# A change to a kernel

A Trainium2 kernel in Tile. Each change is traced through the code before it is run; then its result is given, and at the end why.

## The inputs

From the reference program:

~~~python
D_MODEL = 2048
BATCH = 1
SEQ = 256
DEPTH = 1
DEC_BATCH = 8
DEC_SEQ = 4
PAST_LEN = 2048
PAGE_SIZE = 128
N_HEADS = 8
HEAD_DIM = D_MODEL // 16
ATTN_WIDTH = N_HEADS * HEAD_DIM
MOBA_BLOCK = 256
MOBA_TOPK = 3
Q_BLOCK = 16
ROPE_THETA = 500000.0
ROPE_DIM = HEAD_DIM // 4
GMLP_GROUPS = 8
GMLP_CHUNK = 128
GMLP_WIDTH = D_MODEL // 2
GMLP_GROUP_DIM = GMLP_WIDTH // GMLP_GROUPS
IN_WIDTH = 3 * ATTN_WIDTH + 2 * GMLP_WIDTH
FFN_HIDDEN = -(-8 * D_MODEL // (3 * 256)) * 256
PLE_DIM = 256
NORM_EPS = 1e-6
NEG_INF = -1e30
kernel_name = "moba_gmlp_gated_hybrid_step"
_drawn_inputs = setup_inputs
def setup_inputs(seed: int = 0) -> dict:
    key = jax.random.key(seed)
    ks = jax.random.split(key, 32)
    f32 = jnp.float32
    n_pages = PAST_LEN // PAGE_SIZE
    n_used = DEC_BATCH * n_pages
    n_pool = n_used + max(1, n_used // 4)
    def nrm(k, shape, scale):
        return jax.random.normal(k, shape, f32) * scale
    def gain(k, shape):
        return 1.0 + 0.05 * jax.random.normal(k, shape, f32)
    page_table = jax.random.permutation(ks[0], n_pool)[:n_used].reshape(DEC_BATCH, n_pages).astype(jnp.int32)
    return {
        "x_prompt": nrm(ks[1], (BATCH, SEQ, D_MODEL), 1.0),
        "x_sample": nrm(ks[2], (DEC_BATCH, DEC_SEQ, D_MODEL), 1.0),
        "cache_k": nrm(ks[3], (DEPTH, n_pool, PAGE_SIZE, N_HEADS, HEAD_DIM), 1.0),
        "cache_v": nrm(ks[4], (DEPTH, n_pool, PAGE_SIZE, N_HEADS, HEAD_DIM), 1.0),
        "page_table": page_table,
        "p_prompt": nrm(ks[5], (DEPTH, BATCH, SEQ, PLE_DIM), 1.0),
        "p_sample": nrm(ks[6], (DEPTH, DEC_BATCH, DEC_SEQ, PLE_DIM), 1.0),
        "g_pre_mix": gain(ks[7], (DEPTH, D_MODEL)),
        "w_in": nrm(ks[8], (DEPTH, D_MODEL, IN_WIDTH), D_MODEL ** -0.5),
        "g_vnorm": gain(ks[9], (DEPTH, GMLP_WIDTH)),
        "w_spatial": nrm(ks[10], (DEPTH, GMLP_GROUPS, GMLP_CHUNK, GMLP_CHUNK), GMLP_CHUNK ** -0.5),
        "b_spatial": 1.0 + 0.1 * jax.random.normal(ks[11], (DEPTH, GMLP_GROUPS, GMLP_CHUNK), f32),
        "w_a_out": nrm(ks[12], (DEPTH, ATTN_WIDTH, D_MODEL), ATTN_WIDTH ** -0.5),
        "w_b_out": nrm(ks[13], (DEPTH, GMLP_WIDTH, D_MODEL), GMLP_WIDTH ** -0.5),
        "w_gate": nrm(ks[14], (DEPTH, D_MODEL, 2 * D_MODEL), D_MODEL ** -0.5),
        "w_o": nrm(ks[15], (DEPTH, D_MODEL, D_MODEL), D_MODEL ** -0.5),
        "g_post_mix": gain(ks[16], (DEPTH, D_MODEL)),
        "g_pre_ffn": gain(ks[17], (DEPTH, D_MODEL)),
        "w_ffn_in": nrm(ks[18], (DEPTH, D_MODEL, 2 * FFN_HIDDEN), D_MODEL ** -0.5),
        "w_ffn_out": nrm(ks[19], (DEPTH, FFN_HIDDEN, D_MODEL), FFN_HIDDEN ** -0.5),
        "g_post_ffn": gain(ks[20], (DEPTH, D_MODEL)),
        "g_ple": gain(ks[21], (DEPTH, D_MODEL)),
        "w_ple_gate": nrm(ks[22], (DEPTH, D_MODEL, D_MODEL), D_MODEL ** -0.5),
        "w_ple": nrm(ks[23], (DEPTH, PLE_DIM, D_MODEL), PLE_DIM ** -0.5),
    }
def setup_inputs(seed=0):
    import zlib
    import numpy as np
    out = dict(_drawn_inputs(seed))
    spreads = {}
    factors = {'g_ple': 22.71}
    for name, (base, spread) in spreads.items():
        noise = np.random.default_rng([zlib.crc32(name.encode()), seed]).standard_normal(out[name].shape)
        drawn = base * np.exp(spread * noise) if base else spread * noise
        out[name] = __import__('jax').numpy.asarray(drawn.astype(out[name].dtype))
    for name, factor in factors.items():
        out[name] = (out[name] * factor).astype(out[name].dtype)
    return out
~~~

## The kernel

This version passes the check below.

~~~python
from contextlib import ExitStack
import numpy as np
import concourse.bass as bass
import concourse.tile as tile
from concourse import mybir
from concourse._compat import with_exitstack
F32 = mybir.dt.float32
F32R = mybir.dt.float32r
I32 = mybir.dt.int32
AF = mybir.ActivationFunctionType
ALU = mybir.AluOpType
AX = mybir.AxisListType
PSUM = bass.MemoryType.PSUM
D = 2048
KD = D // 128
SEQ = 256
NB = 8
NS = 4
PAST = 2048
PAGE = 128
NPG = PAST // PAGE
H = 8
HD = 128
TOPK = 3
BLK = 256
NBLK = PAST // BLK
NPOOL = 160
FF = 5632
PLE = 256
EPS = 1e-6
NEG = -1e30
T = SEQ + NB * NS
TS = NB * NS
SCALE = HD ** -0.5
GC = 256
QUADS = NPG // 4
WR, BIG, MAIN = 4, 3, 490.0
C_ID, C_G, C_OWN, C_L = 0, 128, 256, 256 + TS * NB
C_PERM = C_L + NBLK * NBLK
C_CAUS, C_COS, C_SIN = 0, 128, 128 + T
C_MIX = C_SIN + T
C_TRI, C_BD, C_R = 0, 128, 128 + NB
C_GM = C_R + TS
def constants():
    i = np.arange(128)
    t = np.arange(TS)
    part, h2, q = i // 8 % 4, i // 4 % 2, i % 4
    head = h2 * 4 + i // 32
    perm = np.zeros((128, C_PERM), np.float32)
    perm[:, C_ID:C_ID + 128] = np.eye(128)
    perm[:, C_G:C_G + 128] = (head[:, None] == head[None, :]) & (q[:, None] == q[None, :])
    for b in range(NB):
        ok = (part[:, None] == 0) & (t[None, :] // NS == b) & (t[None, :] % NS <= q[:, None])
        perm[:, C_OWN + b * TS:C_OWN + (b + 1) * TS] = np.where(ok, 0.0, NEG)
    n = np.arange(NBLK)
    perm[:, C_L:C_L + NBLK * NBLK] = (n[None, :] < n[:, None]).reshape(-1)
    c = np.zeros((128, C_MIX), np.float32)
    c[:, C_CAUS:C_CAUS + 128] = np.where(i[None, :] <= i[:, None], 0.0, NEG)
    m = np.zeros((128, C_GM), np.float32)
    m[:, C_TRI:C_TRI + 128] = (i[:, None] <= i[None, :])
    m[:TS, C_BD:C_BD + NB] = t[:, None] // NS == np.arange(NB)[None, :]
    m[:NS, C_R:C_R + TS] = np.arange(NS)[:, None] == t[None, :] % NS
    half = HD // 8
    e = (np.float32(-2.0) * np.arange(half, dtype=np.float32) / np.float32(2 * half)).astype(np.float32)
    freqs = np.power(np.float32(500000.0), e).astype(np.float32)
    pos = np.concatenate([np.arange(SEQ), PAST + t % NS]).astype(np.float32)
    ang = (pos[None, :] * freqs[:, None]).astype(np.float32)
    c[:2 * half, C_COS:C_COS + T] = np.tile(np.cos(ang), (2, 1))
    c[:2 * half, C_SIN:C_SIN + T] = np.concatenate([-np.sin(ang), np.sin(ang)])
    return perm, c, m
def drain(gen):
    for _ in gen:
        pass
def weave(a, ta, b, tb):
    pa = pb = 0.0
    while a or b:
        if a and (not b or pa * tb <= pb * ta):
            c = next(a, None)
            if c is None:
                a = None
            else:
                pa += c
                yield c
        else:
            c = next(b, None)
            if c is None:
                b = None
            else:
                pb += c
@with_exitstack
def tile_hybrid_step(ctx: ExitStack, tc: tile.TileContext, a: dict, o: list):
    nc = tc.nc
    y_p, y_s, kp_o, vp_o, ks_o, vs_o, gv_o = o
    perm = ctx.enter_context(tc.tile_pool(name="perm", bufs=1, side="left"))
    def pool(name, side):
        st = ExitStack()
        return st.enter_context(tc.tile_pool(name=name, bufs=1, side=side, reuse_waits="tile")), st
    p_h, end_h = pool("p_h", "left")
    p_kv, end_kv = pool("p_kv", "left")
    p_x0, end_x0 = pool("p_x0", "right")
    acc = ctx.enter_context(tc.tile_pool(name="acc", bufs=4, space=PSUM))
    aux = ctx.enter_context(tc.tile_pool(name="aux", bufs=3, space=PSUM))
    long = ctx.enter_context(tc.tile_pool(name="long", bufs=1, space=PSUM))
    cst = perm.tile([128, 128], F32, name="cst")
    nc.sync.dma_start(cst, a["c_perm"][:, :128])
    ident = cst
    x_tok = [p_x0.tile([128, D], F32, name=f"x{j}") for j in range(3)]
    xp = a["x_prompt"].rearrange("b s d -> (b s) d")
    xs = a["x_sample"].rearrange("b s d -> (b s) d")
    srcs = [(xp[0:128], 128), (xp[128:256], 128), (xs, TS)]
    for (src, n), t in zip(srcs, x_tok):
        nc.sync.dma_start(t[:n], src)
    gl = p_x0.tile([88, 128], F32, name="gl")
    for i, name in enumerate(["g_pre_mix", "g_post_mix", "g_pre_ffn", "g_post_ffn", "g_ple"]):
        nc.scalar.dma_start(gl[16 * i:16 * i + 16], a[name].rearrange("l (k p) -> (l k) p", p=128))
    nc.scalar.dma_start(gl[80:88], a["g_vnorm"].rearrange("l (k p) -> (l k) p", p=128))
    pt_sb = p_kv.tile([1, NB * NPG], I32, name="pt_sb")
    nc.scalar.dma_start(pt_sb, a["page_table"].rearrange("b n -> (b n)")[None, :])
    kcst = p_kv.tile([128, C_PERM - 128], F32, name="kcst")
    nc.scalar.dma_start(kcst, a["c_perm"][:, 128:])
    ones_d = perm.tile([128, 128], F32, name="ones_d")
    nc.vector.memset(ones_d, 1.0 / D)
    def bank(shape, name, pool=None, tag=None):
        return (pool or aux).tile(shape, F32, name=name, tag=tag or (pool or aux).name)
    gains = perm.tile([128, 88], F32, name="gains")
    gp = bank([128, 88], "gp")
    nc.tensor.transpose(gp, gl, ident[:88, :88])
    nc.vector.tensor_copy(gains, gp)
    g_pre, g_pm, g_pf, g_pof, g_pl, g_vn = (gains[:, 16 * i:min(16 * i + 16, 88)] for i in range(6))
    def rstd_of(dst, ms):
        nc.vector.tensor_scalar(dst, ms, EPS, None, op0=ALU.add)
        nc.vector.reciprocal(dst, dst)
        nc.scalar.activation(dst, dst, AF.Sqrt)
    hh = p_h.tile([128, KD, T], F32R, name="hh")
    hl = p_h.tile([128, KD, T], F32R, name="hl")
    for j, ((_, n), t) in enumerate(zip(srcs, x_tok)):
        st = p_x0.tile([128, 3], F32, name="st", bufs=3)
        for c in range(2):
            junk = perm.tile([128, 1024], F32, name="junk", tag="wl", bufs=3)
            nc.scalar.activation(junk[:n], t[:n, c * 1024:c * 1024 + 1024], AF.Square, accum_out=st[:n, c:c + 1])
        nc.vector.tensor_tensor(st[:n, 2:3], st[:n, 0:1], st[:n, 1:2], ALU.add)
        nc.vector.tensor_scalar(st[:n, 2:3], st[:n, 2:3], 1.0 / D, None, op0=ALU.mult)
        rstd_of(st[:n, 2:3], st[:n, 2:3])
        nc.vector.tensor_scalar(t[:n], t[:n], st[:n, 2:3], None, op0=ALU.mult)
    for k in range(KD):
        pt = bank([128, T], "pt")
        for j, ((_, n), t) in enumerate(zip(srcs, x_tok)):
            nc.tensor.transpose(pt[:, j * 128:j * 128 + n], t[:n, k * 128:k * 128 + 128], ident[:n, :n])
        nc.scalar.activation(hh[:, k], pt, AF.Copy, scale=g_pre[:, k:k + 1])
        nc.vector.scalar_tensor_tensor(hl[:, k], pt, g_pre[:, k:k + 1], hh[:, k], op0=ALU.mult, op1=ALU.subtract)
    end_x0.close()
    p_a, end_a = pool("p_a", "right")
    cm = p_a.tile([128, C_MIX], F32, name="cm")
    nc.scalar.dma_start(cm, a["c_mix"])
    def product(w, c0, ks, part, done, name):
        accs = [bank([128, T], f"{name}{t}", acc) for t in range(2)]
        n = len(ks)
        for k0 in range(0, n, 4):
            m = min(4, n - k0)
            raw = perm.tile([128, 4, GC], F32, name="wr", bufs=WR)
            r0 = ks[k0] * 128
            nc.sync.dma_start(raw[:, :m], w[r0:r0 + m * 128, c0:c0 + GC].rearrange("(k p) c -> p k c", p=128))
            wh = perm.tile([128, 4, GC], F32R, name="wh", bufs=3)
            wl = perm.tile([128, 4, GC], F32R, name="wl", tag="wl", bufs=3)
            nc.scalar.copy(wh[:, :m], raw[:, :m])
            nc.vector.tensor_tensor(wl[:, :m], raw[:, :m], wh[:, :m], ALU.subtract)
            for i in range(m):
                k = k0 + i
                xh, xl = part(k)
                for t in range(2):
                    c = slice(t * 128, t * 128 + 128)
                    nc.tensor.matmul(accs[t], wh[:, i, c], xh, start=k == 0, stop=False)
                    nc.tensor.matmul(accs[t], wh[:, i, c], xl, start=False, stop=False)
                    nc.tensor.matmul(accs[t], wl[:, i, c], xh, start=False, stop=k == n - 1)
            yield 0.74 * m
        done(accs)
        yield 0.0
    K16, K8 = list(range(16)), list(range(8))
    def hpart(k):
        return hh[:, k], hl[:, k]
    w_in = a["w_in"].rearrange("l k c -> (l k) c")
    w_gate = a["w_gate"].rearrange("l k c -> (l k) c")
    A = p_h.tile([128, H, T], F32, name="A")
    qT = A
    kT = p_a.tile([128, H, T], F32, name="kT")
    v_tok = p_a.tile([128, 2, H * HD], F32, name="v_tok")
    vo = p_kv.tile([TS, H * HD], F32, name="vo")
    cos = cm[:32, C_COS:C_COS + T][:, None, :].to_broadcast([32, 2, T])
    sin = cm[:32, C_SIN:C_SIN + T][:, None, :].to_broadcast([32, 2, T])
    swap = [(i + 16) % 32 for i in range(32)]
    def rope(dst, accs, h):
        for t in range(2):
            nc.scalar.copy(dst[:, h + t], accs[t])
        r = p_a.tile([32, 2, T], F32, name="rope", bufs=1)
        nc.vector.stream_shuffle(r, dst[:32, h:h + 2], swap)
        nc.vector.tensor_tensor(r, r, sin, ALU.mult)
        nc.vector.tensor_tensor(dst[:32, h:h + 2], dst[:32, h:h + 2], cos, ALU.mult)
        nc.vector.tensor_tensor(dst[:32, h:h + 2], dst[:32, h:h + 2], r, ALU.add)
    def to_tokens(src, dst, dst_s):
        pt = bank([128, 3, 128], "tt")
        for j in range(3):
            n = 128 if j < 2 else TS
            nc.tensor.transpose(pt[:n, j], src[:, j * 128:j * 128 + n], ident)
        nc.scalar.copy(dst, pt[:, 0:2])
        nc.vector.tensor_copy(dst_s, pt[:TS, 2])
    def rows(out_p):
        return out_p.rearrange("l b (j p) h d -> p (l b j) (h d)", p=128)
    def q_gen():
        for g in range(4):
            yield from product(w_in, g * GC, K16, hpart, lambda x, g=g: rope(qT, x, 2 * g), "q")
    qs = p_kv.tile([128, H, TS], F32, name="qs")
    ko = p_kv.tile([128, H, TS], F32, name="ko")
    def k_gen():
        def done(x, h):
            rope(kT, x, h)
            c = p_a.tile([128, 2, GC], F32, name="k_tok", bufs=2)
            cs = p_a.tile([TS, GC], F32, name="ks_tok", bufs=2)
            for t in range(2):
                to_tokens(kT[:, h + t], c[:, :, t * 128:t * 128 + 128], cs[:, t * 128:t * 128 + 128])
            nc.gpsimd.dma_start(rows(kp_o)[:, :, h * HD:h * HD + GC], c)
            nc.gpsimd.dma_start(ks_o.rearrange("l b s h d -> (l b s) (h d)")[:, h * HD:h * HD + GC], cs)
        for g in range(4):
            yield from product(w_in, H * HD + g * GC, K16, hpart, lambda x, g=g: done(x, 2 * g), "k")
        nc.gpsimd.tensor_copy(ko, kT[:, :, SEQ:])
    def v_gen():
        def done(x, h):
            for t in range(2):
                vT = p_a.tile([128, T], F32, name="vT", bufs=2)
                nc.scalar.copy(vT, x[t])
                c = slice((h + t) * HD, (h + t) * HD + HD)
                to_tokens(vT, v_tok[:, :, c], vo[:, c])
        for g in range(4):
            yield from product(w_in, 2 * H * HD + g * GC, K16, hpart, lambda x, g=g: done(x, 2 * g), "v")
        nc.gpsimd.dma_start(rows(vp_o), v_tok)
        nc.gpsimd.dma_start(vs_o.rearrange("l b s h d -> (l b s) (h d)"), vo)
    caus = cm[:, C_CAUS:C_CAUS + 128]
    def softmax2(s, n):
        st = p_a.tile([128, 4], F32, name="sm2", bufs=2)
        nc.vector.tensor_reduce(st[:, 0:2], s, axis=AX.X, op=ALU.max)
        nc.vector.tensor_tensor(s, s, st[:, 0:2][:, :, None].to_broadcast([128, 2, n]), ALU.subtract)
        nc.scalar.activation(s, s, AF.Exp)
        nc.vector.tensor_reduce(st[:, 2:4], s, axis=AX.X, op=ALU.add)
        nc.vector.reciprocal(st[:, 2:4], st[:, 2:4])
        nc.vector.tensor_tensor(s, s, st[:, 2:4][:, :, None].to_broadcast([128, 2, n]), ALU.mult)
    def prompt_gen():
        for h in range(0, H, 2):
            p0 = p_a.tile([128, 2, 128], F32, name="p0", bufs=1)
            p1 = p_a.tile([128, 2, 256], F32, name="p1", bufs=1)
            cb = caus[:, None, :].to_broadcast([128, 2, 128])
            s0 = bank([128, 2, 128], "s0")
            s1 = bank([128, 2, 256], "s1")
            for t in range(2):
                nc.tensor.matmul(s0[:, t], qT[:, h + t, 0:128], kT[:, h + t, 0:128], start=True, stop=True)
            for t in range(2):
                nc.tensor.matmul(s1[:, t], qT[:, h + t, 128:256], kT[:, h + t, 0:256], start=True, stop=True)
            nc.vector.scalar_tensor_tensor(p0, s0, SCALE, cb, op0=ALU.mult, op1=ALU.add)
            nc.scalar.activation(p1[:, :, 0:128], s1[:, :, 0:128], AF.Copy, scale=SCALE)
            nc.vector.scalar_tensor_tensor(p1[:, :, 128:256], s1[:, :, 128:256], SCALE, cb, op0=ALU.mult, op1=ALU.add)
            softmax2(p0, 128)
            softmax2(p1, 256)
            yield 2.8
            for t in range(2):
                tp = bank([128, 3, 128], "tp")
                nc.tensor.transpose(tp[:, 0], p0[:, t], ident)
                nc.tensor.transpose(tp[:, 1], p1[:, t, 0:128], ident)
                nc.tensor.transpose(tp[:, 2], p1[:, t, 128:256], ident)
                pT = p_a.tile([128, 3, 128], F32, name="pT", bufs=1)
                nc.vector.tensor_copy(pT, tp)
                ov = bank([128, 256], "ov")
                v0 = v_tok[:, 0, (h + t) * 128:(h + t + 1) * 128]
                v1 = v_tok[:, 1, (h + t) * 128:(h + t + 1) * 128]
                nc.tensor.matmul(ov[:, 0:128], v0, pT[:, 0], start=True, stop=True)
                nc.tensor.matmul(ov[:, 128:256], v0, pT[:, 1], start=True, stop=False)
                nc.tensor.matmul(ov[:, 128:256], v1, pT[:, 2], start=False, stop=True)
                nc.scalar.copy(A[:, h + t, 0:SEQ], ov)
            yield 2.0
    w_b = a["w_b_out"].rearrange("l k c -> (l k) c")
    late = {}
    def gmlp_gen():
        p_bb, late["end_bb"] = pool("p_bb", "right")
        p_g, end_g = pool("p_g", "right")
        late["p_bb"] = p_bb
        gm = p_g.tile([128, C_GM], F32, name="gm")
        nc.sync.dma_start(gm, a["c_gm"])
        wsp = p_g.tile([128, H, 128], F32, name="wsp", tag="vn")
        nc.sync.dma_start(wsp, a["w_spatial"].rearrange("l g t s -> t (l g) s"))
        brow = p_g.tile([H, 128], F32, name="brow")
        nc.sync.dma_start(brow, a["b_spatial"].rearrange("l g t -> (l g) t"))
        wst = p_g.tile([128, H, 128], F32, name="wst")
        tri = gm[:, C_TRI:C_TRI + 128][:, None, :].to_broadcast([128, 4, 128])
        for g in range(0, H, 4):
            tp = bank([128, 4, 128], "wt")
            for t in range(4):
                nc.tensor.transpose(tp[:, t], wsp[:, g + t], ident)
            nc.vector.tensor_tensor(wst[:, g:g + 4], tp, tri, ALU.mult)
        w4 = p_g.tile([NS, H, NS], F32, name="w4")
        nc.vector.tensor_copy(w4, wst[:NS, :, :NS])
        rp = bank([TS, H, NS], "rp")
        nc.tensor.matmul(rp, gm[:NS, C_R:C_R + TS], w4, start=True, stop=True)
        wr = p_g.tile([TS, H, NS], F32, name="w4r")
        nc.vector.tensor_copy(wr, rp)
        bd = p_g.tile([TS, H, NB, NS], F32, name="bd")
        for g in range(H):
            nc.vector.tensor_tensor(bd[:, g], wr[:, g][:, None, :].to_broadcast([TS, NB, NS]),
                                    gm[:TS, C_BD:C_BD + NB][:, :, None].to_broadcast([TS, NB, NS]), ALU.mult)
        bs = p_g.tile([H, NB, NS], F32, name="bs")
        nc.vector.tensor_copy(bs, brow[:, :NS][:, None, :].to_broadcast([H, NB, NS]))
        yield 2.0
        vg = p_bb.tile([128, H, T], F32, name="vg", tag="bb")
        st = p_g.tile([128, T], F32, name="lnst")
        s2 = p_g.tile([128, T], F32, name="lns2")
        def done_vg(x, h):
            for t in range(2):
                nc.scalar.activation(vg[:, h + t], x[t], AF.Gelu_apprx_tanh)
        for g in range(4):
            yield from product(w_in, 3 * H * HD + H * 128 + g * GC, K16, hpart, lambda x, g=g: done_vg(x, 2 * g), "g")
        def mean(src):
            ps = bank([128, T], "lnp")
            nc.tensor.matmul(ps, ones_d, src, start=True, stop=True)
            return ps
        nc.vector.tensor_reduce(st, vg.rearrange("p g t -> p t g"), axis=AX.X, op=ALU.add)
        m = mean(st)
        nc.scalar.mul(st, m, float(D // (H * 128)))
        nc.vector.tensor_tensor(vg, vg, st[:, None, :].to_broadcast([128, H, T]), ALU.subtract)
        for g in range(H):
            sq = p_g.tile([128, T], F32, name="lnsq", bufs=2)
            nc.scalar.activation(s2 if g == 0 else sq, vg[:, g], AF.Square)
            if g:
                nc.vector.tensor_tensor(s2, s2, sq, ALU.add)
        m = mean(s2)
        nc.scalar.mul(s2, m, float(D // (H * 128)))
        rstd_of(s2, s2)
        yield 2.0
        vn = p_g.tile([128, 2, H * 128], F32, name="vn", tag="vn")
        vns = p_g.tile([TS, H * 128], F32, name="vns")
        for g in range(H):
            nc.vector.scalar_tensor_tensor(vg[:, g], vg[:, g], g_vn[:, g:g + 1], s2, op0=ALU.mult, op1=ALU.mult)
            c = slice(g * 128, g * 128 + 128)
            to_tokens(vg[:, g], vn[:, :, c], vns[:, c])
            if g % 2:
                yield 0.8
        nc.gpsimd.dma_start(gv_o.rearrange("l b s c -> (l b s) c"), vns)
        bb = p_bb.tile([128, 2, H, T], F32R, name="bhl", tag="bb")
        late["bb"] = bb
        def sel(g):
            return ident[:H, g:g + 1].to_broadcast([H, 128])
        def done_u(x, h):
            for t in range(2):
                g = h + t
                u = p_g.tile([128, T], F32, name="u", bufs=2)
                nc.scalar.activation(u, x[t], AF.Gelu_apprx_tanh)
                sp = bank([128, T], "sp")
                for c in range(2):
                    cs = slice(c * 128, c * 128 + 128)
                    nc.tensor.matmul(sp[:, cs], vn[:, c, g * 128:g * 128 + 128], wst[:, g], start=True, stop=False)
                    nc.tensor.matmul(sp[:, cs], sel(g), brow, start=False, stop=True)
                nc.tensor.matmul(sp[:, SEQ:], vns[:, g * 128:g * 128 + 128], bd[:, g].rearrange("p b s -> p (b s)"),
                                 start=True, stop=False)
                nc.tensor.matmul(sp[:, SEQ:], sel(g), bs.rearrange("p b s -> p (b s)"), start=False, stop=True)
                nc.vector.tensor_tensor(u, u, sp, ALU.mult)
                nc.scalar.copy(bb[:, 0, g], u)
                nc.vector.tensor_tensor(bb[:, 1, g], u, bb[:, 0, g], ALU.subtract)
        for g in range(4):
            yield from product(w_in, 3 * H * HD + g * GC, K16, hpart, lambda x, g=g: done_u(x, 2 * g), "u")
        end_g.close()
    def gate_gen():
        p_t, late["end_t"] = pool("p_t", "right")
        late["p_t"] = p_t
        tb = p_t.tile([128, KD, T], F32, name="tb")
        bb = late["bb"]
        def done_b(x, g):
            for t in range(2):
                nc.scalar.copy(tb[:, 2 * g + t], x[t])
        def done_g(x, g):
            for t in range(2):
                m = 2 * g + t
                sg = p_t.tile([128, T], F32, name="sg", bufs=4)
                nc.scalar.activation(sg, x[t], AF.Sigmoid)
                nc.vector.tensor_tensor(tb[:, m], tb[:, m], sg, ALU.mult)
        def done_a(x, g):
            for t in range(2):
                nc.scalar.activation(ta[:, 2 * g + t], x[t], AF.Sigmoid)
        for g in range(8):
            yield from product(w_b, g * GC, K8, lambda k: (bb[:, 0, k], bb[:, 1, k]), lambda x, g=g: done_b(x, g), "b")
        ta = late["p_bb"].tile([128, KD, T], F32, name="ta", tag="bb")
        late["ta"], late["tb"] = ta, tb
        for g in range(8):
            yield from product(w_gate, D + g * GC, K16, hpart, lambda x, g=g: done_g(x, g), "gb")
        for g in range(8):
            yield from product(w_gate, g * GC, K16, hpart, lambda x, g=g: done_a(x, g), "ga")
    def main_gen():
        yield from v_gen()
        yield from prompt_gen()
        end_a.close()
        yield from gmlp_gen()
        yield from gate_gen()
    ck = a["cache_k"].rearrange("l n p h d -> (l n) p (h d)")
    cv = a["cache_v"].rearrange("l n p h d -> (l n) p (h d)")
    same = kcst[:, C_G - 128:C_G]
    own = kcst[:, C_OWN - 128:C_OWN - 128 + NB * TS].rearrange("p (b t) -> p b t", t=TS)
    before = kcst[:, C_L - 128:C_L - 128 + NBLK * NBLK].rearrange("p (n m) -> p n m", m=NBLK)
    inv = p_kv.tile([128, NB], F32, name="inv")
    qr = p_kv.tile([128, 4, H, TS], F32, name="qr")
    qb = [p_kv.tile([128, 32, 32], F32, name=f"qb{i}") for i in range(2)]
    qo = [p_kv.tile([128, H, 32], F32, name=f"qo{i}") for i in range(2)]
    mx = [p_kv.tile([128, 32], F32, name=f"mx{i}") for i in range(2)]
    P = [None] * NB
    issued = []
    def page_loads(src, b, t, dsts):
        with ExitStack() as st:
            if len(issued) >= 4:
                st.enter_context(tc.issue_after(issued[-4].ins))
            r = nc.sync.value_load(pt_sb[0:1, b * NPG + t:b * NPG + t + 1], min_val=0, max_val=NPOOL - 1)
        pg = src[bass.ds(r, 1)]
        for dst, view in dsts:
            d = nc.sync.dma_start(dst, view(pg))
        issued.append(d)
    def q_parts():
        for t in qb + qo + mx:
            nc.gpsimd.memset(t, 0.0)
        spread = p_kv.tile([128, 4, 4, 32], F32, name="spread", tag="page", bufs=3)
        nc.vector.tensor_copy(spread, ident.rearrange("p (d i) -> p d i", i=32)[:, :, None, :].to_broadcast([128, 4, 4, 32]))
        for half in range(2):
            ps = bank([128, 2, H, TS], "qrp")
            for i in range(2):
                dq = 2 * half + i
                nc.tensor.matmul(ps[:, i], spread[:, dq].rearrange("p a i -> p (a i)"),
                                 qs, start=True, stop=True)
            nc.scalar.copy(qr[:, 2 * half:2 * half + 2], ps)
    def pages(s):
        return s[:, :PAST // 4].rearrange("p (n j t) -> p n t j", t=4, j=32)
    def scores(b):
        Q = qb[b % 2].rearrange("p (h d g) c -> p h d g c", h=2, d=4)
        for part in range(4):
            r = slice(32 * part, 32 * part + 32)
            for h2 in range(2):
                c = 8 * part + 4 * h2
                nc.gpsimd.tensor_copy(Q[r, h2, :, :, c:c + 4], qr[r, :, 4 * h2:4 * h2 + 4, b * NS:b * NS + NS])
        sp = bank([128, NPG, 32], "scores", long)
        for quad in range(QUADS):
            kt = [p_kv.tile([128, 4, 512], F32, name="kt", tag="big", bufs=BIG) for _ in range(2)]
            for t in range(4):
                raw = p_kv.tile([128, H * HD], F32, name="page", bufs=3)
                page_loads(ck, b, 4 * quad + t, [(raw, lambda pg: pg.rearrange("o p c -> (o p) c"))])
                for h2 in range(2):
                    nc.vector.transpose(kt[h2][:, t], raw[:, 512 * h2:512 * h2 + 512])
                if t < 3:
                    yield 1.0
            for h2 in range(2):
                for dq in range(4):
                    for g in range(4):
                        nc.tensor.matmul(sp[32 * g:32 * g + 32, 4 * quad:4 * quad + 4], Q[:, h2, dq, g],
                                         kt[h2][:, :, 128 * g + 32 * dq:128 * g + 32 * dq + 32],
                                         start=h2 == 0 and dq == 0, stop=h2 == 1 and dq == 3)
            yield 1.0
        P[b] = p_kv.tile([128, PAST // 4 + TS], F32, name=f"P{b}")
        nc.scalar.activation(pages(P[b]), sp.rearrange("p (n t) j -> p n t j", t=4), AF.Copy, scale=SCALE)
    def softmax(b):
        s = P[b]
        w = qo[b % 2].rearrange("p (h g) c -> p h g c", h=2)
        q4 = qs[:, :, b * NS:b * NS + NS].rearrange("p (h g) q -> p h g q", h=2)
        for h2 in range(2):
            nc.gpsimd.tensor_copy(w[:, h2, :, 4 * h2:4 * h2 + 4], q4[:, h2])
        op = bank([128, TS], "own")
        for h2 in range(2):
            for g in range(4):
                nc.tensor.matmul(op[32 * g:32 * g + 32], w[:, h2, g], ko[:, 4 * h2 + g], start=h2 == 0, stop=h2 == 1)
        so = s[:, PAST // 4:]
        nc.vector.scalar_tensor_tensor(so, op, SCALE, own[:, b], op0=ALU.mult, op1=ALU.add)
        gp = p_kv.tile([128, QUADS, 4], F32, name="gpage", bufs=2)
        nc.vector.tensor_reduce(gp, pages(s), axis=AX.X, op=ALU.add)
        g = p_kv.tile([128, NBLK], F32, name="gate", bufs=2)
        nc.vector.tensor_reduce(g, gp.rearrange("p n (u v) -> p (n u) v", v=2), axis=AX.X, op=ALU.add)
        gs = bank([128, NBLK], "gsum")
        nc.tensor.matmul(gs, same, g, start=True, stop=True)
        nc.vector.tensor_copy(g, gs)
        gn = g[:, :, None].to_broadcast([128, NBLK, NBLK])
        gm = g[:, None, :].to_broadcast([128, NBLK, NBLK])
        gt = p_kv.tile([128, NBLK, NBLK], F32, name="gt")
        ge = p_kv.tile([128, NBLK, NBLK], F32, name="ge")
        nc.vector.tensor_tensor(gt, gm, gn, ALU.is_gt)
        nc.vector.tensor_tensor(ge, gm, gn, ALU.is_equal)
        nc.vector.tensor_tensor(ge, ge, before, ALU.mult)
        nc.vector.tensor_tensor(gt, gt, ge, ALU.add)
        pen = p_kv.tile([128, NBLK], F32, name="pen", bufs=2)
        nc.vector.tensor_reduce(pen, gt, axis=AX.X, op=ALU.add)
        nc.vector.tensor_scalar(gp.rearrange("p n (u v) -> p (n u) v", v=2), pen[:, :, None].to_broadcast([128, NBLK, 2]),
                                float(TOPK) - 0.5, NEG, op0=ALU.is_gt, op1=ALU.mult)
        nc.vector.tensor_tensor(pages(s), pages(s), gp[:, :, :, None].to_broadcast([128, QUADS, 4, 32]), ALU.add)
        m = mx[b % 2]
        nc.vector.tensor_reduce(m[:, 0:1], s, axis=AX.X, op=ALU.max)
        mt = p_kv.tile([128, 32], F32, name="mt", bufs=2)
        nc.vector.transpose(mt, m)
        mr = p_kv.tile([128, 8], F32, name="mr", bufs=2)
        nc.vector.tensor_reduce(mr, mt.rearrange("p (a k) -> p k a", k=8), axis=AX.X, op=ALU.max)
        nc.vector.tensor_scalar(mt.rearrange("p (a k) -> p a k", k=8), mr[:, None, :].to_broadcast([128, 4, 8]),
                                -1.0, None, op0=ALU.mult)
        nm = p_kv.tile([128, 32], F32, name="nm", bufs=2)
        nc.vector.transpose(nm, mt)
        rs = p_kv.tile([128, 1], F32, name="rs", bufs=2)
        nc.scalar.activation(s, s, AF.Exp, bias=nm[:, 0:1], accum_out=rs)
        rp = bank([128, 1], "rsum")
        nc.tensor.matmul(rp, same, rs, start=True, stop=True)
        nc.vector.reciprocal(inv[:, b:b + 1], rp)
    def weights_T(b):
        t = p_kv.tile([128, 1024], F32, name="pt", tag="page", bufs=3)
        pp = bank([128, QUADS, 128], "ptp")
        for quad in range(QUADS):
            nc.tensor.transpose(pp[:, quad], P[b][:, quad * 128:quad * 128 + 128], ident)
        po = bank([TS, 128], "pop")
        nc.tensor.matmul(po, P[b][:, PAST // 4:], ident, start=True, stop=True)
        nc.scalar.copy(t[:, 0:512], pp.rearrange("p n r -> p (n r)"))
        nc.scalar.copy(t[:TS, 512:640], po)
        nc.gpsimd.memset(t[:, 640:896], 0.0)
        return t
    def values(b, t):
        pT = t[:, 0:512].rearrange("p (n r) -> p n r", r=128)
        oa = bank([128, 2, HD], "values", long)
        vv = vo.rearrange("p (h g d) -> p h g d", h=2, d=HD)
        for g in range(4):
            nc.tensor.matmul(oa[32 * g:32 * g + 8], t[:TS, 512 + 32 * g:512 + 32 * g + 8], vv[:, :, g],
                             start=True, stop=False)
        for quad in range(QUADS):
            vt = [p_kv.tile([128, 2, H * HD], F32, name="vt", tag="big", bufs=BIG) for _ in range(2)]
            for i in range(4):
                page_loads(cv, b, 4 * quad + i, [
                    (vt[half][i::4], lambda pg, half=half: pg[:, half * 64:half * 64 + 64].rearrange(
                        "o (a j) c -> j (o a) c", j=32)) for half in range(2)])
                if i < 3:
                    yield 1.0
            for part in range(4):
                v = vt[part // 2][:, part % 2].rearrange("p (h g d) -> p h g d", h=2, d=HD)
                for g in range(4):
                    nc.tensor.matmul(oa[32 * g:32 * g + 8], pT[:, quad, 32 * g + 8 * part:32 * g + 8 * part + 8],
                                     v[:, :, g], start=False, stop=quad == QUADS - 1 and part == 3)
            yield 1.0
        ob = t[:, 640:896].rearrange("p (h d) -> p h d", h=2)
        for g in range(4):
            r = slice(32 * g, 32 * g + 8)
            if g % 2:
                nc.scalar.activation(ob[r], oa[r], AF.Copy, scale=inv[r, b:b + 1])
            else:
                nc.vector.tensor_scalar(ob[r], oa[r], inv[r, b:b + 1], None, op0=ALU.mult)
        at = bank([128, H, NS], "at")
        for h2 in range(2):
            pick = ident.rearrange("p (g r) -> p g r", r=32)[:, :, 4 * h2:4 * h2 + 4]
            nc.tensor.matmul(at[:, 4 * h2:4 * h2 + 4], ob[:, h2], pick, start=True, stop=True)
        nc.vector.tensor_copy(A[:, :, SEQ + b * NS:SEQ + b * NS + NS], at)
    def cache_gen():
        for b in range(NB):
            yield from scores(b)
            if b:
                softmax(b - 1)
        softmax(NB - 1)
        t = weights_T(0)
        for b in range(NB):
            nxt = weights_T(b + 1) if b < NB - 1 else None
            yield from values(b, t)
            t = nxt
    drain(q_gen())
    nc.gpsimd.tensor_copy(qs, qT[:, :, SEQ:])
    drain(k_gen())
    q_parts()
    drain(weave(main_gen(), MAIN, cache_gen(), 256.0))
    end_kv.close()
    ta, tb = late["ta"], late["tb"]
    p_ab, end_ab = pool("p_ab", "right")
    ah = p_ab.tile([128, H, T], F32R, name="ah")
    al = p_ab.tile([128, H, T], F32R, name="al")
    nc.scalar.copy(ah, A)
    nc.vector.tensor_tensor(al, A, ah, ALU.subtract)
    end_h.close()
    p_x, _x = pool("p_x", "left")
    x1 = p_x.tile([128, KD, T], F32, name="x1")
    p_m, end_m = pool("p_m", "left")
    mh = p_m.tile([128, KD, T], F32R, name="mh")
    ml = p_m.tile([128, KD, T], F32R, name="ml")
    mo_f = p_m.tile([128, KD, T], F32, name="mo_f")
    w_a = a["w_a_out"].rearrange("l k c -> (l k) c")
    def mix_gen():
        for g in range(8):
            def done(x):
                for t in range(2):
                    m = 2 * g + t
                    nc.vector.tensor_tensor(ta[:, m], ta[:, m], x[t], ALU.mult)
                    nc.vector.tensor_tensor(ta[:, m], ta[:, m], tb[:, m], ALU.add)
                    nc.scalar.copy(mh[:, m], ta[:, m])
                    nc.vector.tensor_tensor(ml[:, m], ta[:, m], mh[:, m], ALU.subtract)
            yield from product(w_a, g * GC, K8, lambda k: (ah[:, k], al[:, k]), done, "a")
    drain(mix_gen())
    end_ab.close()
    late["end_t"].close()
    late["end_bb"].close()
    p_xt, end_xt = pool("p_xt", "left")
    for c in range(4):
        xc = [p_xt.tile([128, 512], F32, name=f"xc{j}", bufs=2) for j in range(3)]
        for (src, n), t in zip(srcs, xc):
            nc.sync.dma_start(t[:n], src[:, c * 512:c * 512 + 512])
        for k in range(4):
            pt = bank([128, T], "pt")
            for j, ((_, n), t) in enumerate(zip(srcs, xc)):
                nc.tensor.transpose(pt[:, j * 128:j * 128 + n], t[:n, k * 128:k * 128 + 128], ident[:n, :n])
            nc.vector.tensor_copy(x1[:, 4 * c + k], pt)
    w_o = a["w_o"].rearrange("l k c -> (l k) c")
    p_n, end_n = pool("p_n", "right")
    ssq = {}
    def add_square(key, src):
        if key not in ssq:
            ssq[key] = p_n.tile([128, T], F32, name=f"ssq_{key}", tag="ssq", bufs=2)
            nc.scalar.activation(ssq[key], src, AF.Square)
        else:
            q = p_n.tile([128, T], F32, name="sq", bufs=3)
            nc.scalar.activation(q, src, AF.Square)
            nc.gpsimd.tensor_tensor(ssq[key], ssq[key], q, ALU.add)
    def norm_of(key):
        ps = bank([128, T], "nrm")
        nc.tensor.matmul(ps, ones_d, ssq[key], start=True, stop=True)
        r = p_n.tile([128, T], F32, name=f"r_{key}", tag="rstd", bufs=3)
        rstd_of(r, ps)
        return r
    def wo_done(x, g):
        for t in range(2):
            nc.scalar.copy(mo_f[:, 2 * g + t], x[t])
            add_square("mo", mo_f[:, 2 * g + t])
    for g in range(8):
        drain(product(w_o, g * GC, K16, lambda k: (mh[:, k], ml[:, k]), lambda x, g=g: wo_done(x, g), "o"))
    p_z, end_z = pool("p_z", "right")
    zh = p_z.tile([128, KD, T], F32R, name="zh")
    zl = p_z.tile([128, KD, T], F32R, name="zl")
    def residual(src, rstd, g_post, g_next, key):
        for m in range(KD):
            nc.vector.scalar_tensor_tensor(src[:, m], src[:, m], g_post[:, m:m + 1], rstd, op0=ALU.mult, op1=ALU.mult)
            nc.vector.tensor_tensor(x1[:, m], x1[:, m], src[:, m], ALU.add)
            nc.scalar.activation(zh[:, m], x1[:, m], AF.Copy, scale=g_next[:, m:m + 1])
            nc.vector.scalar_tensor_tensor(zl[:, m], x1[:, m], g_next[:, m:m + 1], zh[:, m],
                                           op0=ALU.mult, op1=ALU.subtract)
            add_square(key, x1[:, m])
    residual(mo_f, norm_of("mo"), g_pm, g_pf, "x1")
    end_xt.close()
    end_m.close()
    r2 = norm_of("x1")
    w_fi = a["w_ffn_in"].rearrange("l k c -> (l k) c")
    w_fo = a["w_ffn_out"].rearrange("l k c -> (l k) c")
    HT = FF // 128 // 2
    p_f, end_f = pool("p_f", "left")
    dh = p_f.tile([128, HT, T], F32R, name="dh", tag="dh")
    dl = p_f.tile([128, HT, T], F32R, name="dl")
    fo = p_f.tile([128, KD, T], F32, name="fo")
    def zpart(k):
        return zh[:, k], zl[:, k]
    for half in range(2):
        for g in range(HT // 2):
            c0 = half * HT * 128 + g * GC
            sg = [p_f.tile([128, T], F32, name="fs", bufs=4) for _ in range(2)]
            def done_a(x):
                for t in range(2):
                    nc.vector.tensor_tensor(sg[t], x[t], r2, ALU.mult)
                    nc.scalar.activation(sg[t], sg[t], AF.Silu)
                    nc.vector.tensor_tensor(sg[t], sg[t], r2, ALU.mult)
            def done_g(x):
                for t in range(2):
                    m = 2 * g + t
                    nc.vector.tensor_tensor(sg[t], sg[t], x[t], ALU.mult)
                    nc.scalar.copy(dh[:, m], sg[t])
                    nc.vector.tensor_tensor(dl[:, m], sg[t], dh[:, m], ALU.subtract)
            drain(product(w_fi, c0, K16, zpart, done_a, "fa"))
            drain(product(w_fi, FF + c0, K16, zpart, done_g, "fg"))
        def fo_done(x, g):
            for t in range(2):
                m = 2 * g + t
                if half == 0:
                    nc.scalar.copy(fo[:, m], x[t])
                else:
                    nc.vector.tensor_tensor(fo[:, m], fo[:, m], x[t], ALU.add)
                    add_square("fo", fo[:, m])
        ks = list(range(half * HT, half * HT + HT))
        for g in range(8):
            drain(product(w_fo, g * GC, ks, lambda k: (dh[:, k], dl[:, k]), lambda x, g=g: fo_done(x, g), "f"))
    pp_ = a["p_prompt"].rearrange("l b s c -> (l b s) c")
    ps_ = a["p_sample"].rearrange("l b s c -> (l b s) c")
    psrc = [(pp_[0:128], 128), (pp_[128:256], 128), (ps_, TS)]
    p_tok = [p_n.tile([128, PLE], F32, name=f"ptok{j}") for j in range(3)]
    for (src, n), t in zip(psrc, p_tok):
        nc.sync.dma_start(t[:n], src)
    ph = p_n.tile([128, 2, T], F32R, name="ph")
    pl = p_n.tile([128, 2, T], F32R, name="pl")
    for k in range(2):
        pt = bank([128, T], "pt")
        for j, ((_, n), t) in enumerate(zip(psrc, p_tok)):
            nc.tensor.transpose(pt[:, j * 128:j * 128 + n], t[:n, k * 128:k * 128 + 128], ident[:n, :n])
        nc.scalar.copy(ph[:, k], pt)
        nc.vector.tensor_tensor(pl[:, k], pt, ph[:, k], ALU.subtract)
    w_ple = a["w_ple"].rearrange("l k c -> (l k) c")
    w_pg = a["w_ple_gate"].rearrange("l k c -> (l k) c")
    le = p_f.tile([128, KD, T], F32, name="le", tag="dh")
    def le_done(x, g):
        for t in range(2):
            nc.scalar.copy(le[:, 2 * g + t], x[t])
    for g in range(8):
        drain(product(w_ple, g * GC, [0, 1], lambda k: (ph[:, k], pl[:, k]), lambda x, g=g: le_done(x, g), "le"))
    residual(fo, norm_of("fo"), g_pof, g_pl, "x2")
    r3 = norm_of("x2")
    outs = [y_p.rearrange("b s d -> (b s) d")[0:128], y_p.rearrange("b s d -> (b s) d")[128:256],
            y_s.rearrange("b s d -> (b s) d")]
    def pg_done(x, g):
        for t in range(2):
            m = 2 * g + t
            gt = p_f.tile([128, T], F32, name="pgt", tag="fs", bufs=4)
            nc.vector.tensor_tensor(gt, x[t], r3, ALU.mult)
            nc.scalar.activation(gt, gt, AF.Sigmoid)
            nc.vector.tensor_tensor(gt, gt, le[:, m], ALU.mult)
            nc.vector.tensor_tensor(x1[:, m], x1[:, m], gt, ALU.add)
        if g % 2 == 0:
            return
        for j in range(3):
            n = 128 if j < 2 else TS
            pt = bank([128, 512], "yt")
            for i in range(4):
                nc.tensor.transpose(pt[:n, i * 128:i * 128 + 128], x1[:, 2 * g - 2 + i, j * 128:j * 128 + n], ident)
            yt = p_n.tile([128, 512], F32, name="yt", bufs=3)
            nc.scalar.copy(yt[:n], pt[:n])
            nc.sync.dma_start(outs[j][:, (g // 2) * 512:(g // 2) * 512 + 512], yt[:n])
    for g in range(8):
        drain(product(w_pg, g * GC, K16, zpart, lambda x, g=g: pg_done(x, g), "pg"))
    for end in (end_f, _x, end_z, end_n):
        end.close()
_INS = ["x_prompt", "x_sample", "cache_k", "cache_v", "page_table", "p_prompt", "p_sample", "g_pre_mix", "w_in",
        "g_vnorm", "w_spatial", "b_spatial", "w_a_out", "w_b_out", "w_gate", "w_o", "g_post_mix", "g_pre_ffn",
        "w_ffn_in", "w_ffn_out", "g_post_ffn", "g_ple", "w_ple_gate", "w_ple"]
_OUTS = [(1, SEQ, D), (NB, NS, D), (1, 1, SEQ, H, HD), (1, 1, SEQ, H, HD), (1, NB, NS, H, HD), (1, NB, NS, H, HD),
         (1, NB, NS, H * 128)]
def kernel(**inputs):
    import concourse.bacc as _bacc
    from concourse.bass_utils import run_bass_kernel_spmd as _run
    nc = _bacc.Bacc("TRN2", target_bir_lowering=False, num_devices=1)
    c_perm, c_mix, c_gm = constants()
    given = {n: np.ascontiguousarray(inputs[n]) for n in _INS} | {"c_perm": c_perm, "c_mix": c_mix, "c_gm": c_gm}
    arrays, args = {}, {}
    for name, v in given.items():
        arrays[f"in_{name}"] = v
        args[name] = nc.dram_tensor(f"in_{name}", v.shape, mybir.dt.from_np(v.dtype), kind="ExternalInput").ap()
    outs = [nc.dram_tensor(f"out_{i}", s, F32, kind="ExternalOutput").ap() for i, s in enumerate(_OUTS)]
    with tile.TileContext(nc) as tc:
        tile_hybrid_step(tc, args, outs)
    r = _run(nc, [arrays], core_ids=[0])
    return tuple(r.results[0][f"out_{i}"] for i in range(len(_OUTS)))
~~~

## The check

Each version is built for the chip and then run in the instruction-level simulator with its race detector on. The run must end, and the outputs must be finite and agree with the reference within bounds. A version can fail by a data race, a semaphore race, a deadlock, NaN or inf, wrong values, a read of memory that it has not written, or a refusal by the build. The simulator fills memory that was never written with NaN and refuses most reads of bytes that still belong to an earlier tile. Tile gives a tile its slot at its first write; tiles of one tag take their slots in the order in which the code first writes them, while other ready work may be reordered; a deadlock over slots is found when the kernel is built.

## Change 1, to the kernel above

~~~diff
--- before.py
+++ after.py
@@ -34,7 +34,7 @@
 SCALE = HD ** -0.5
 GC = 256
 QUADS = NPG // 4
-WR, BIG, MAIN = 4, 3, 490.0
+WR, BIG, PG, PT, MAIN = 4, 4, 3, 1, 440.0
 C_ID, C_G, C_OWN, C_L = 0, 128, 256, 256 + TS * NB
 C_PERM = C_L + NBLK * NBLK
 C_CAUS, C_COS, C_SIN = 0, 128, 128 + T
@@ -389,7 +389,6 @@
         for g in range(8):
             yield from product(w_gate, g * GC, K16, hpart, lambda x, g=g: done_a(x, g), "ga")
     def main_gen():
-        yield from v_gen()
         yield from prompt_gen()
         end_a.close()
         yield from gmlp_gen()
@@ -418,7 +417,7 @@
     def q_parts():
         for t in qb + qo + mx:
             nc.gpsimd.memset(t, 0.0)
-        spread = p_kv.tile([128, 4, 4, 32], F32, name="spread", tag="page", bufs=3)
+        spread = p_kv.tile([128, 4, 4, 32], F32, name="spread", tag="page", bufs=PG)
         nc.vector.tensor_copy(spread, ident.rearrange("p (d i) -> p d i", i=32)[:, :, None, :].to_broadcast([128, 4, 4, 32]))
         for half in range(2):
             ps = bank([128, 2, H, TS], "qrp")
@@ -440,7 +439,7 @@
         for quad in range(QUADS):
             kt = [p_kv.tile([128, 4, 512], F32, name="kt", tag="big", bufs=BIG) for _ in range(2)]
             for t in range(4):
-                raw = p_kv.tile([128, H * HD], F32, name="page", bufs=3)
+                raw = p_kv.tile([128, H * HD], F32, name="page", bufs=PG)
                 page_loads(ck, b, 4 * quad + t, [(raw, lambda pg: pg.rearrange("o p c -> (o p) c"))])
                 for h2 in range(2):
                     nc.vector.transpose(kt[h2][:, t], raw[:, 512 * h2:512 * h2 + 512])
@@ -453,7 +452,7 @@
                                          kt[h2][:, :, 128 * g + 32 * dq:128 * g + 32 * dq + 32],
                                          start=h2 == 0 and dq == 0, stop=h2 == 1 and dq == 3)
             yield 1.0
-        P[b] = p_kv.tile([128, PAST // 4 + TS], F32, name=f"P{b}")
+        P[b] = p_kv.tile([128, PAST // 4 + TS], F32, name=f"P{b}", tag="P", bufs=3)
         nc.scalar.activation(pages(P[b]), sp.rearrange("p (n t) j -> p n t j", t=4), AF.Copy, scale=SCALE)
     def softmax(b):
         s = P[b]
@@ -503,7 +502,7 @@
         nc.tensor.matmul(rp, same, rs, start=True, stop=True)
         nc.vector.reciprocal(inv[:, b:b + 1], rp)
     def weights_T(b):
-        t = p_kv.tile([128, 1024], F32, name="pt", tag="page", bufs=3)
+        t = p_kv.tile([128, 896], F32, name="pt", bufs=PT)
         pp = bank([128, QUADS, 128], "ptp")
         for quad in range(QUADS):
             nc.tensor.transpose(pp[:, quad], P[b][:, quad * 128:quad * 128 + 128], ident)
@@ -546,22 +545,33 @@
             pick = ident.rearrange("p (g r) -> p g r", r=32)[:, :, 4 * h2:4 * h2 + 4]
             nc.tensor.matmul(at[:, 4 * h2:4 * h2 + 4], ob[:, h2], pick, start=True, stop=True)
         nc.vector.tensor_copy(A[:, :, SEQ + b * NS:SEQ + b * NS + NS], at)
+    def by_fours(gens):
+        while gens:
+            for g in list(gens):
+                for _ in range(4):
+                    if next(g, None) is None:
+                        gens.remove(g)
+                        break
+                    yield 1.0
+    def first_gen():
+        for b in range(2):
+            yield from scores(b)
+            softmax(b)
     def cache_gen():
         for b in range(NB):
-            yield from scores(b)
-            if b:
-                softmax(b - 1)
-        softmax(NB - 1)
-        t = weights_T(0)
-        for b in range(NB):
-            nxt = weights_T(b + 1) if b < NB - 1 else None
-            yield from values(b, t)
-            t = nxt
+            t = weights_T(b)
+            gens = [values(b, t)]
+            if b + 2 < NB:
+                gens.append(scores(b + 2))
+            yield from by_fours(gens)
+            if b + 2 < NB:
+                softmax(b + 2)
     drain(q_gen())
     nc.gpsimd.tensor_copy(qs, qT[:, :, SEQ:])
     drain(k_gen())
     q_parts()
-    drain(weave(main_gen(), MAIN, cache_gen(), 256.0))
+    drain(weave(v_gen(), 47.0, first_gen(), 32.0))
+    drain(weave(main_gen(), MAIN, cache_gen(), 224.0))
     end_kv.close()
     ta, tb = late["ta"], late["tb"]
     p_ab, end_ab = pool("p_ab", "right")
~~~

### Trace

1. The hunks in order.
- Constants: `BIG` goes from 3 to 4 (tag "big", 8 KiB slots), with new `PG = 3`, `PT = 1` and `MAIN = 440.0`.
- `main_gen` loses `v_gen()`.
- `spread` and `page` take `bufs=PG`, still 3.
- `P[b]` moves from eight separate tiles to tag "P" with 3 slots.
- `pt` leaves tag "page" for its own tag, shape [128, 896], 1 slot.
- New `by_fours` and `first_gen`; `cache_gen` interleaves `values(b)` with `scores(b + 2)`. This touches PSUM pool `long`, tag "big", `qb`, `qo`, `mx` and `inv`.
- Two weaves: `v_gen` with `first_gen`, then `main_gen` with `cache_gen`.

2. SBUF growth in `p_kv`, per partition. "big" adds 8192 B. `P` is (512 + 32) × 4 = 2176 B, and eight tiles become three, which saves 10880 B. `pt` adds 896 × 4 = 3584 B. The net is +896 B. The full total depends on pool placement that is not printed, so no sum is formed. A refusal for space remains a small possibility.

3. Shape of `pt`. The highest index used is `t[:, 640:896]`, in the memset and in `ob`. Width 896 covers it exactly.

4. First weave. `first_gen` runs `scores(0)`, `softmax(0)`, `scores(1)`, `softmax(1)`. `softmax` reads `qs` and `ko`, both written before `q_parts()`. Each `sp` takes the single `long` bank and is released after the `activation(pages(P[b]), sp...)` copy, so `scores(1)` follows `scores(0)` cleanly. `vo` and `v_tok` are complete after the first `drain`, before `values(0)` and `prompt_gen` read them. P0 and P1 hold two of the three "P" slots.

5. The pool `long`: `long = ... tc.tile_pool(name="long", bufs=1, space=PSUM)`. In `bank`, the tag is `tag or (pool or aux).name`. Both `sp = bank([128, NPG, 32], "scores", long)` and `oa = bank([128, 2, HD], "values", long)` therefore carry tag "long" and share one slot. PSUM is 4 + 3 + 1 = 8 banks, and the diff leaves these pools unchanged. In the passing code all `scores` finish before the first `values`, so one tile of the tag is live at a time. Are two live together now?

6. `by_fours` by hand for b = 0, `gens = [values(0, t), scores(2)]`. Each generator yields 4 times per quad: three yields inside the page loop, one after the matmuls.
- Round 1, `values(0)`: four `start=True` matmuls write `oa`, which takes the slot. `vt` pair V0 is loaded and the quad 0 matmuls accumulate into `oa`.
- Round 1, `scores(2)`: `kt` pair K0 is filled by `nc.vector.transpose`; the quad 0 matmuls give `sp` its first write.
- Rounds 2 to 4 alternate V1, K1, V2, K2, V3, K3.
- Round 5: the `next` on `values(0)` runs the `ob[r]` scaling from `oa`, the last reads of `oa`, and ends. `scores(2)` then copies `sp` into P2.

So `sp` is first written in round 1, while `oa` has writers in rounds 2 to 4 and readers in round 5. `sp` cannot have the slot until `oa` is released after round 5's reads.

7. Can reordering rescue this? `oa` is first written before `sp`, which agrees with tag order. The `sp` matmuls may wait while other ready work, including the later `oa` matmuls, moves ahead. That alone is no cycle. The question is whether `values(0)` can finish without any matmul of `scores(2)` running. Its needs include `t`, `vo`, the page loads and slots of tag "big".

8. Tag "big", 4 slots. First writes follow code order: V0a, V0b, K0a, K0b, V1a, V1b, K1a, K1b, V2a, V2b, and so on. The `kt` tiles of `scores(1)` are free by then.
- V0a, V0b take two slots; K0a, K0b take the other two.
- V0 is released after the quad 0 `oa` matmuls. V1a, V1b take those two slots.
- K0 is read only by `nc.tensor.matmul(sp[...], Q[:, h2, dq, g], kt[h2][...])`, which needs the `long` slot held by `oa`. K0 stays held.
- V1 is released after the quad 1 `oa` matmuls. Next in order are K1a, K1b. Their transposes need only a page (tag "page", released once transposed), so they take the two free slots.
- All four slots now hold K0a, K0b, K1a, K1b, each waiting on an `sp` matmul.
- V2a needs a slot for its `dma_start`, and it may not be first written ahead of K1a and K1b.

9. The cycle. V2a waits for a "big" slot. A slot frees only when the `sp` matmuls read K0. Those wait for the `long` slot. `long` frees only after `ob[r]` reads `oa`, which follows the matmuls of quads 2 and 3 on V2 and V3. No line breaks the ring, and it holds on every schedule because both tag orders are fixed by the code. It appears on the first trip, b = 0, and again for b = 1 to 5. For b = 6 and 7 `gens` holds `values` only and there is no overlap.

10. Remaining places.
- "P" with 3 slots: P2 takes the third. P0 is last read in `weights_T(0)`, so P3, written at the end of trip b = 1, finds a slot. At most P(b+1), P(b+2) and a released P(b) coexist.
- `pt` with 1 slot: `weights_T(b + 1)` is written after `values(b)` has finished with `t`, so the order is consistent.
- `qb[b % 2]`, `qo`, `mx`: each is rewritten in the same columns after its earlier readers, and Tile tracks that.
- `inv[:, b]` is written in `softmax(b)`, before `values(b)` reads it.
- `A[:, :, SEQ + ...]` is written by `values(0)` earlier than before. `prompt_gen` reads and writes only columns 0:256 of `qT`, and `qs` already holds the sample columns.
- Accumulation flags: `sp` and `oa` never hold the bank together under one slot, so their `start=True` matmuls cannot clear each other's written-bits.

11. Weighing. The slot cycle of steps 8 and 9, between the one `long` bank and the four "big" slots, is certain and is found when the kernel is built. A space refusal from the extra 896 B is only possible and is not shown by the printed lines. No race or wrong value would be reached before the build stops. The forecast is a deadlock over slots.

Verdict before the run: it deadlocks (chance of passing: 4 in 100).

### Result

The version deadlocked.

~~~text
DeadlockException: Deadlock detected!
Tile pt_4081 (needed by I-4091, InstMemset from kernel.py::513) is waiting for a slot of tag 'pt' (without tag= or offset=, a tile's tag is its name) of pool 'p_kv' (bufs=1); all of that tag's slots are held by pt_2739.
Tile scores_2894 (needed by I-2996, InstMatmult from kernel.py::451) is waiting for a slot of tag 'long' of pool 'long' (bufs=1); all of that tag's slots are held by values_2750.
Tile vt_3391 (needed by I-3402, InstDMACopy from kernel.py::415) is waiting for a slot of tag 'big' of pool 'p_kv' (bufs=4); all of that tag's slots are held by kt_2895, kt_2896, kt_3215, kt_3216.
Tile u_4820 (needed by I-4821, InstActivation from kernel.py::351) is waiting for a slot of tag 'u' (without tag= or offset=, a tile's tag is its name) of pool 'p_g' (bufs=2); all of that tag's slots are held by u_4564, u_4576.
Tile u0_5114 (needed by I-5122, InstMatmult from kernel.py::172) is waiting for a slot of tag 'acc' of pool 'acc' (bufs=4); all of that tag's slots are held by u0_4588, u0_4844, u1_4589, u1_4845.
Tile wh_5285 (needed by I-5287, InstTensorCopy from kernel.py::165) is waiting for a slot of tag 'wh' (without tag= or offset=, a tile's tag is its name) of pool 'perm' (bufs=3); all of that tag's slots are held by wh_5118, wh_5172, wh_5213.
Tile wr_5612 (needed by I-5613, InstDMACopy from kernel.py::162) is waiting for a slot of tag 'wr' (without tag= or offset=, a tile's tag is its name) of pool 'perm' (bufs=4); all of that tag's slots are held by wr_5283, wr_5357, wr_5445, wr_5560.
If the tiles on a line above must be live at the same time, raise bufs= for their tag or give some of them another tag.
  line 753, in kernel: with tile.TileContext(nc) as tc:
~~~

## Trying a fix

Step 9 found it: `scores_2894` waits for `values_2750` in pool `long`, `vt_3391` for the four `kt` tiles 2895, 2896, 3215 and 3216. The other lines, `pt_4081` included, wait downstream. `sp` and `oa` need two slots; PSUM is full, so `aux` gives one.

~~~diff
--- before.py
+++ after.py
@@ -100,6 +100,6 @@
     p_x0, end_x0 = pool("p_x0", "right")
     acc = ctx.enter_context(tc.tile_pool(name="acc", bufs=4, space=PSUM))
-    aux = ctx.enter_context(tc.tile_pool(name="aux", bufs=3, space=PSUM))
-    long = ctx.enter_context(tc.tile_pool(name="long", bufs=1, space=PSUM))
+    aux = ctx.enter_context(tc.tile_pool(name="aux", bufs=2, space=PSUM))
+    long = ctx.enter_context(tc.tile_pool(name="long", bufs=2, space=PSUM))
     cst = perm.tile([128, 128], F32, name="cst")
     nc.sync.dma_start(cst, a["c_perm"][:, :128])
~~~

PSUM stays at 4 + 2 + 2 = 8 banks. `sp` and `oa` now coexist, so the K0 matmuls free "big" slots for V2. In code order no more than two `aux` tiles are live: `s0` with `s1`, `tp` with `ov`, or `pp` with `po`. Their readers need no third one. The remaining risk is SBUF space, tightest with `p_g` open: roughly 212,400 of about 212,800 bytes. Tags "P" and "pt" release in order. Chance of passing: 90 in 100.

The patched version passed the check.

The pass confirms that the slot cycle is gone and everything fits. It does not test `aux` against `acc` as the donor, nor any chip. The patch cures the fault for the check and keeps the interleaving; it gives up one `aux` bank's overlap. The forecast's "`tp` with `ov`" is false: `tensor_copy(pT, tp)` is the last read of `tp` and precedes the first write of `ov`. The limit of two still holds.

## Why change 1 failed

The rule comes from Tile's allocator: a tile gets its slot at its first write, tiles of one tag are first written in code order, and the slot frees only after the holder's last use. Before the change `cache_gen` finished every `scores` before the first `values`, so `bufs=1` was enough. The waits on 'u', 'acc', 'wh' and 'wr' likely follow from `aux` tiles ordered behind stalled ones, such as `at`.

On a chip. The build stops while the instructions are being ordered, so no program exists and nothing reaches a chip.

The trace in hindsight. Steps 8 and 9 decided the case, and they hold. The space sum of step 2 recounts as 8192 − 5 × 2176 + 3584 = +896 B. Its statement that the total depends on placement that is not printed is false, and so is step 11's that the printed lines do not show the space: the pools' sides, their closings and the tile shapes are printed, and with `p_g` open they give the total of roughly 212,400 bytes. The patched version keeps the same SBUF tiles, so its pass settles that doubt. It also keeps `PT = 1` and "P" with 3 slots, which bears out step 10 on both tags. The step's remark that `sp` and `oa` never hold the bank together rested on one slot; in the patched version each has a bank of its own, so their `start=True` matmuls still cannot clear each other's written-bits. The trace did not foresee the waits on 'pt', 'u', 'acc', 'wh' and 'wr'.

To carry over. When a change interleaves two generators that used to run one after the other, list every tag they share, including the tag a helper such as `bank` derives from the pool name, and count the tiles live together against `bufs`. Where one tile must wait, check whether its unread inputs fill a second shared tag that the slot's holder still needs.
